# A change to a kernel

A Trainium2 kernel in raw Bass. Each change is traced through the code before it is run; then its result is given, and at the end why.

## The inputs

From the reference program:

~~~python
D_MODEL = 1024
BATCH = 1
SEQ = 512
DEPTH = 2
CHUNK = 64
Q_BLOCK = 128
ROPE_THETA = 10000.0
EPS = 1e-6
NEG_INF = -1e30
A_HEADS = 8
A_KV_HEADS = 2
A_HEAD_DIM = 64
A_WINDOW = 128
A_WIN_CHUNKS = A_WINDOW // CHUNK
MLA_HEADS = 8
MLA_Q_RANK = 256
MLA_KV_RANK = 128
MLA_NOPE = 64
MLA_ROPE = 32
MLA_V = 64
FOX_HEADS = 8
FOX_HEAD_DIM = 64
N_BRANCH = 3
BRANCH_WIDTH = 512
P_HEADS = 8
P_NKEYS = 128
P_EXPERTS = P_NKEYS * P_NKEYS
P_DKEY = 128
P_HALF = P_DKEY // 2
P_TOPK = 16
P_TOKEN_BLOCK = 128
IN_SIZES = (A_HEADS * A_HEAD_DIM, A_KV_HEADS * A_HEAD_DIM, A_KV_HEADS * A_HEAD_DIM,
            MLA_Q_RANK, MLA_KV_RANK, MLA_ROPE,
            FOX_HEADS * FOX_HEAD_DIM, FOX_HEADS * FOX_HEAD_DIM, FOX_HEADS * FOX_HEAD_DIM, FOX_HEADS,
            N_BRANCH * D_MODEL)
IN_COLS = sum(IN_SIZES)
kernel_name = "hybrid_chunk_causal_swa_mla_fox_peer"
~~~

The reference program's inputs, by name, type and shape:

~~~text
x: float32 [1, 512, 1024]
c: float32 [1, 1024]
w_ada: float32 [2, 1024, 6144]
b_ada: float32 [2, 6144]
norm1_g: float32 [2, 1024]
norm2_g: float32 [2, 1024]
w_in: float32 [2, 1024, 5800]
b_gate: float32 [2, 3072]
b_forget: float32 [2, 8]
swa_sink: float32 [2, 8]
swa_qnorm: float32 [2, 64]
swa_knorm: float32 [2, 64]
mla_q_norm: float32 [2, 256]
mla_w_q_up: float32 [2, 256, 768]
mla_kv_norm: float32 [2, 128]
mla_w_kv_up: float32 [2, 128, 1024]
mla_qnorm: float32 [2, 96]
mla_knorm: float32 [2, 96]
fox_qnorm: float32 [2, 64]
fox_knorm: float32 [2, 64]
w_branch: float32 [2, 3, 512, 1024]
w_out: float32 [2, 1024, 1024]
peer_w_q: float32 [2, 1024, 1024]
peer_sub_keys: float32 [2, 2, 128, 64]
peer_u: float32 [2, 16384, 1024]
peer_v: float32 [2, 16384, 1024]
~~~

## The kernel

This version passes the check below. Parts that the changes do not touch are left out, as marked.

~~~python
from contextlib import ExitStack
import numpy as np
import concourse.bass as bass
from concourse import mybir
F32 = mybir.dt.float32
F32R = mybir.dt.float32r
BF16 = mybir.dt.bfloat16
U32 = mybir.dt.uint32
ALU = mybir.AluOpType
ACT = mybir.ActivationFunctionType
AX = mybir.AxisListType
ds = bass.ds
# ... lines 13 to 31 left out
def ring(first, n):
    return [(first + i) % SLOTS for i in range(n)]
COLUMNS = {"query": 6, "select": 12, "route": 24, "rest": 8}
QUERY_TILES = 2
DOWN = 8
TILES = {
# ... lines 38 to 48 left out
    "rest": (1, [0, 1, 2, 3] * 2),
    "down": (KEYS // DOWN, [0, 1, 2, 3] * 2),
}
STAGES = ["ada", "norm1", "swa_kv", "swa", "mla_c", "mla", "fox", "gates", "w_out",
          "norm2", "query", "select", "route", "rest", "down",
          "picked", "early", "routed", "late", "summed"]
PHASES = ["ada", "norm1", "swa_kv", "swa", "mla_c", "mla", "fox", "gates", "w_out", "norm2", "experts"]
STEPS = {"ada": 2, "norm1": 1, "swa_kv": 1, "swa": PAIRS, "mla_c": 1, "mla": PAIRS, "fox": PAIRS,
         "gates": 4, "w_out": 2, "norm2": 1, "query": 4, "select": TT, "route": 2,
         "rest": 1, "down": KEYS // DOWN,
# ... lines 59 to 61 left out
for _name, _w in COLUMNS.items():
# ... lines 63 to 65 left out
EXPERT_STAGES = tuple(COLUMNS) + ("down",)
# ... lines 67 to 85 left out
    def __init__(self, sem, per_step, credit=8):
        self.sem = sem
# ... lines 88 to 94 left out
    def at(self, stage, layer, step, n):
        return layer * self.per_layer + step * self.per_step.get(stage, 0) + (self.base[stage] + n)
class Chain:
    def __init__(self, eng, own):
        self.eng, self.own = eng, own
    def begin(self, stage, layer, step, start=0):
# ... lines 101 to 109 left out
    def settle_for_search(self):
        self.settle()
        self.eng.sem_inc(self.held, 1)
# ... lines 113 to 121 left out
def build_trunk(nc, x_t, stream, vecs, consts, c_t, tab_u, tab_v, u_rows, v_rows, out_t, route_dram, act_dram, layers=LAYERS):
    stages = PHASES
    ctx = ExitStack()
    with ctx:
# ... lines 126 to 130 left out
        def signal(name, per_step, credit=8):
            signals.append(Signal(sem(name), per_step, credit))
            return signals[-1]
# ... lines 134 to 148 left out
        at = [0]
# ... lines 150 to 159 left out
        oT = [carve(4 * T, [4, T]) for _ in range(3)]
# ... lines 161 to 188 left out
        at[0] = shared
# ... lines 190 to 192 left out
        rest = carve(8 * 128, [8, 128])
# ... lines 194 to 202 left out
        at[0] = shared
        route = [carve(128 * TOKENS, [128, TOKENS]) for _ in range(2)]
# ... lines 205 to 226 left out
        u_parts = [sb("u_hi", [128, 4, 1024], F32R), sb("u_lo", [128, 4, 1024], F32R)]
# ... lines 228 to 252 left out
        tile_loaded = [signal(f"tile_loaded{s}", {n: 16 * k.count(s) for n, (_, k) in TILES.items()}, credit=0)
                       for s in range(SLOTS)]
        tile_used = signal("tile_used", {n: len(k) for n, (_, k) in TILES.items() if n not in EXPERT_STAGES}, credit=8)
        boundary = sem("boundary")
        held = sem("held")
# ... lines 258 to 260 left out
        stream_rstd = signal("stream_rstd", {"norm1": 1, "norm2": 1})
        stream_scaled = signal("stream_scaled", {"norm1": KT, "norm2": KT})
        tiles_n = {"swa_kv": 2, "swa": 1, "mla_c": 5, "mla": 5, "fox": 3}
        norms_n = {"swa_kv": 1, "swa": 1, "mla_c": 2, "mla": 4, "fox": 2}
        proj_ready = signal("proj_ready", {"mla_c": 1, "mla": 4, "swa": 1})
        proj_squared = signal("proj_squared", {"swa_kv": 1, "swa": 1, "mla_c": 3, "mla": 4, "fox": 2})
        proj_sums = signal("proj_sums", norms_n)
        sums_read = signal("sums_read", norms_n)
        proj_rstd = signal("proj_rstd", norms_n)
        proj_drained = signal("proj_drained", tiles_n)
        rotated = signal("rotated", {"swa_kv": 1, "swa": 1, "mla": 4})
        rotation_read = signal("rotation_read", {"swa_kv": 1, "swa": 1, "mla": 4})
        qk_ready = signal("qk_ready", {"swa": 1, "mla": 4, "swa_kv": 1})
        operands_installed = signal("operands_installed", {"swa": 1, "mla": 1, "fox": 1})
        values_installed = signal("values_installed", {"mla": 1, "fox": 1})
        U8 = {"swa": 8, "mla": 8, "fox": 8}
        scores_ready = signal("scores_ready", U8)
        max_ready = signal("max_ready", U8)
        probs_ready = signal("probs_ready", U8)
        probs_scaled = signal("probs_scaled", U8)
        probs_turned = signal("probs_turned", U8)
        turned_copied = signal("turned_copied", U8)
        unit_out = signal("unit_out", U8)
        pair_stored = signal("pair_stored", {"swa": 1, "mla": 1, "fox": 1})
        branch_ready = signal("branch_ready", {"gates": 3})
        bias_copied = signal("bias_copied", {"gates": 1})
        gate_h_hi_done = sem("gate_h_hi_done")
        gate_h_lo_done = sem("gate_h_lo_done")
        gate_hi_done = signal("gate_hi_done", {"gates": 6})
        gate_lo_done = signal("gate_lo_done", {"gates": 6})
        gate_open = signal("gate_open", {"gates": 6})
        branch_gated = signal("branch_gated", {"gates": 6})
        mixed = signal("mixed", {"w_out": 4})
# ... lines 294 to 300 stand in the diff
        key_scores = signal("key_scores", {"query": 2})
        key_scores_read = signal("key_scores_read", {"query": 2})
        pick_shifted = signal("pick_shifted", {"select": 1})
        pick_exp = signal("pick_exp", {"select": 1})
        picks_ready = signal("picks_ready", {"select": 3})
        picks_turned = signal("picks_turned", {"picked": 1})
        picks_copied = signal("picks_copied", {"picked": 1})
        Q = DENSE // 2 // 4
        QUADS = {}
        first = 0
        for n in range(COLUMNS["route"]):
            width = 0 if n >= 22 else 3 if n % 5 == 4 else 2
            QUADS[n] = list(range(first, first + width))
            first += width
        assert first == Q, first
        iota_placed = sem("iota_placed")
        onehots_i = signal("onehots_i", {"route": Q})
        onehots_g = signal("onehots_g", {"route": Q})
        route_product = signal("route_product", {"route": Q})
        route_copied = signal("route_copied", {"route": Q})
        route_stored = [Signal(sem(f"route_stored{b}"), {"route": 48}, credit=16) for b in range(2)]
        h_hi_done = sem("h_hi_done")
        h_lo_done = sem("h_lo_done")
        act_loaded = [signal(f"act_loaded{b}", {"down": 16}, credit=0) for b in range(2)]
        g_loaded = [signal(f"g_loaded{b}", {"down": 16}, credit=0) for b in range(2)]
        weighted = signal("weighted", {"down": DOWN})
        a_hi_done = signal("a_hi_done", {"down": DOWN})
        a_lo_done = signal("a_lo_done", {"down": DOWN})
        h_turned = sem("h_turned")
        rows_ready = sem("rows_ready")
        sparse_uses = {"early": 8, "routed": Q, "late": 8, "summed": 8}
        row_gathered = [signal(f"row_gathered{b}", {n: 16 * w // GATHERS for n, w in sparse_uses.items()}, credit=0)
                        for b in range(GATHERS)]
# ... lines 334 to 344 left out
        GATE_TILES = [0, 1, 3, 4, 6, 7]
        def enter(eng, stage, layer):
            eng.wait_ge(boundary, (layer * nstage + stages.index(stage)) * 4 + 1)
            eng.sem_inc(held, 1)
        def leave(eng):
            eng.drain().then_inc(boundary, 1)
        def tile(stage, layer, step, n):
            slots = TILES[stage][1]
            slot, turn = slots[n], slots[:n + 1].count(slots[n])
            loaded = tile_loaded[slot]
            return W[:, slot, :], loaded.sem, loaded.at(stage, layer, step, 16 * turn)
# ... lines 356 to 391 left out
        def column(stage, step, n):
            return step * COLUMNS[stage] + (FIRST_COLUMN[stage] + n - (QUERY_TILES if stage == "query" else 0))
        def gather_slot(k):
            return W[:, 4 + k % GATHERS, :] if k % GATHERS < 2 else gathered_rows[:, k % GATHERS - 2, :]
        def gather_place(k):
            for stage, first, steps, width in (("early", 0, 3, 8), ("routed", 24, 2, Q), ("late", 24 + 2 * Q, 1, 8),
                                               ("summed", SPARSE, 16, 8)):
                if k < first + steps * width:
                    return stage, (k - first) // width, (k - first) % width
# ... lines 401 to 405 left out
        def _(sp):
            sp.dma_start(C[:], consts).then_inc(consts_loaded, 16)
            sp.dma_start(xT[:], x_t).then_inc(x_loaded, 16)
            for b in range(2):
                sp.dma_start(spare[:, b, :], consts[:, 0:16]).then_inc(act_stored[b].sem, 16)
                sp.dma_start(spare[:, 2 + b, :], consts[:, 0:16]).then_inc(route_stored[b].sem, 16)
            with sp.Fori(0, layers) as layer:
                sp.dma_start(V[:], vecs[layer]).then_inc(vecs_loaded, 16)
                sp.dma_start(c_rows, c_t).then_inc(vecs_loaded, 16)
                tenant = {}
                count = 0
                for stage in [s for s in STAGES if s in TILES and s not in EXPERT_STAGES]:
                    steps, slots = TILES[stage]
                    before = [tenant[s] for s in slots if s in tenant]
                    if before:
                        sp.wait_ge(tile_used.sem, layer * tile_used.per_layer + (max(before) + 1))
                        sp.sem_inc(held, 1)
                    with sp.Fori(0, steps) as step:
                        for n, slot in enumerate(slots):
                            same = [i - len(slots) for i in range(len(slots)) if slots[i] == slot] + \
                                   [i for i in range(n) if slots[i] == slot]
                            if steps > 1 or same[-1] >= 0:
                                sp.wait_ge(tile_used.sem, tile_used.at(stage, layer, step, same[-1] + 1))
                            src = stream[layer * STREAM_TILES + step * len(slots) + (count + n)]
                            sp.dma_start(W[:, slot, :], src).then_inc(tile_loaded[slot].sem, 16)
                            tenant[slot] = tile_used.base[stage] + (steps - 1) * len(slots) + n
                    count += steps * len(slots)
                sp.wait_ge(tile_used.sem, layer * tile_used.per_layer + (max(tenant.values()) + 1))
                sp.sem_inc(held, 1)
                for stage in COLUMNS:
                    steps, slots = TILES[stage]
                    with sp.Fori(0, steps) as step:
                        for n, slot in enumerate(slots):
                            sp.wait_ge(col_lo.sem, col_lo.at(stage, layer, step, n + 1 - 4))
                            if is_query(stage, n):
                                src = stream[layer * STREAM_TILES + step * QUERY_TILES + (count + n)]
# ... lines 442 to 448 stand in the diff
                            sp.wait_ge(a_lo_done.sem, a_lo_done.at("down", layer, step, n + 4 - DOWN))
                            sp.dma_start(act_in[:, h].rearrange("p n t -> p (n t)"),
                                         act_dram[:, ds(step * (DOWN * DENSE) + n * DENSE, 4 * DENSE)]
# ... lines 452 to 464 stand in the diff
                    sp.wait_ge(act_stored[b].sem, act_stored[b].at("rest", layer, 0, 64))
                    sp.sem_inc(held, 1)
                load_down(15)
                sp.wait_ge(boundary, (layer + 1) * (nstage * 4) + 1)
                sp.sem_inc(held, 1)
            sp.dma_start(out_t, xT[:]).then_inc(out_stored, 16)
            sp.wait_ge(out_stored, 16)
        @block.tensor
        def _(pe):
            mm = nc.tensor.matmul
            def product3(out, w, a, first, last):
                mm(out, w[0], a[0], start=first, stop=False)
                mm(out, w[0], a[1], start=False, stop=False)
                return mm(out, w[1], a[0], start=False, stop=last)
            def load_wait(stage, layer, step, n):
                w, loaded, value = tile(stage, layer, step, n)
                pe.wait_ge(loaded, value)
                return w
            def project(out, w, act, width=128, off=0, pitch=128, kts=KT):
                for k in range(kts):
                    last = mm(out, w[:, k * pitch + off:k * pitch + off + width], act[:, k, :],
                              start=(k == 0), stop=(k == kts - 1))
                return last
            def release(stage, layer, step, m):
                pe.wait_ge(mod_summed.sem, mod_summed.at(stage, layer, step, m + 1))
                pe.sem_inc(tile_used.sem, 1)
            def stream_norm(stage, layer):
                enter(pe, stage, layer)
                for k in range(KT):
                    pe.wait_ge(squares.sem, squares.at(stage, layer, 0, k + 1))
                    mm(NS[:], cst("ones"), sq[:, k % 2, :], start=(k == 0), stop=(k == KT - 1)
                       ).then_inc(square_sums.sem, 1)
                leave(pe)
# ... lines 498 to 502 left out
            def norm_sums(stage, layer, step, u):
                tiles_, parts, _, _, _, ones, rot = norms(stage)[u]
                first = sum(len(x[0]) for x in norms(stage)[:u])
                for i, n in enumerate(tiles_):
                    pe.wait_ge(proj_squared.sem, proj_squared.at(stage, layer, step, first + i + 1))
                    if i == 0:
                        pe.wait_ge(sums_read.sem, sums_read.at(stage, layer, step, u))
                    last = mm(NS[0:parts, :], ones[0:parts, 0:parts], sq[0:parts, (first + i) % 2, :],
                              start=(i == 0), stop=(i == len(tiles_) - 1))
                last.then_inc(proj_sums.sem, 1)
            def norm_rotate(stage, layer, step, u):
                tiles_, parts, _, _, _, _, rot = norms(stage)[u]
# ... lines 515 to 627 left out
            def pairs(stage, layer):
                enter(pe, stage, layer)
                for _, part in prepare(stage, layer, 0, ("swa_kv", layer, 0, 2)):
# ... lines 631 to 637 left out
            with pe.Fori(0, layers) as layer:
# ... lines 639 to 673 left out
                if "gates" in stages:
                    enter(pe, "gates", layer)
                    pe.wait_ge(gate_h_lo_done, (layer + 1) * KT)
                    pe.sem_inc(held, 1)
# ... lines 678 to 702 left out
                if "experts" in stages:
                    enter(pe, "experts", layer)
                    def product(stage, step, n, first=False, quad=None):
                        pe.wait_ge(col_lo.sem, col_lo.at(stage, layer, step, n + 1))
# ... lines 707 to 711 left out
                        for k in range(KT):
                            if first:
                                pe.wait_ge(h_lo_done, layer * KT + (k + 1))
                                pe.sem_inc(held, 1)
                            last = product3(PS[6 + n % 2][:, 0:width],
                                            [u[:, u_buffer(stage, n), k * 128:(k + 1) * 128] for u in u_parts],
# ... lines 718 to 737 left out
                    def query(step, first=False):
                        for n in range(8):
                            product("query", step, n, first=first and n == 0)
                            if n in (2, 3):
                                score_keys(step, n - 2)
                    query(0, first=True)
                    with pe.Fori(1, STEPS["query"]) as step:
                        query(step)
                    def select(step, former=None):
                        for n in range(12):
                            product("select", step, n)
                            if n == 2 and former is not None:
                                turn_picks(former)
                    def turn_h():
                        pe.wait_ge(key_scores_read.sem, key_scores_read.at("query", layer, STEPS["query"] - 1, 2))
                        pe.sem_inc(held, 1)
                        for k in range(KT):
                            for p in range(2):
                                last = mm(pair[:, k * 128:(k + 1) * 128], h_parts[p][:, k, 0:SPARSE], ident_r[:],
                                          start=(p == 0), stop=(p == 1))
                        last.then_inc(h_turned, 1)
                    for n in range(12):
                        product("select", 0, n)
                        if n == 5:
                            turn_h()
                    select(1)
                    with pe.Fori(2, TT) as step:
                        select(step, step - 1)
                    def quad(step, q):
                        pe.wait_ge(onehots_i.sem, onehots_i.at("route", layer, step, q + 1))
                        pe.wait_ge(onehots_g.sem, onehots_g.at("route", layer, step, q + 1))
                        pe.wait_ge(route_copied.sem, route_copied.at("route", layer, step, q - 2))
                        for t in range(4):
                            last = mm(PS[q % 3][:, t * 128:(t + 1) * 128], oh_i[:, q % 4, t, :], oh_g[:, q % 4, t, :],
                                      start=True, stop=True)
                        last.then_inc(route_product.sem, 1)
                    turn_picks(TT - 1)
                    with pe.Fori(0, STEPS["route"]) as step:
                        for n in range(COLUMNS["route"]):
                            product("route", step, n, quad=quad)
                    for n in range(COLUMNS["rest"]):
# ... lines 779 to 785 stand in the diff
                                t0, d0 = i // 2 * 128, i % 2 * 512
                                if opens and i == 0:
                                    pe.wait_ge(route_copied.sem, route_copied.at("route", layer, STEPS["route"] - 1, Q))
                                    pe.sem_inc(held, 1)
                                if opens and i == 4:
                                    pe.wait_ge(col_read.sem, col_read.at("rest", layer, 0, 8))
                                    pe.sem_inc(held, 1)
                                last = product3(PS[bank][:], [a[:, j % 4, t0:t0 + 128] for a in a_parts],
                                                [v[:, j % 4, d0:d0 + 512] for v in u_parts], opens, ends)
                                if ends and i < 5:
                                    last.then_inc(y_ready, 1)
                            last.then_inc(col_done.sem, 1)
                    outputs(0, first=True)
                    with pe.Fori(1, STEPS["down"] - 1) as step:
                        outputs(step)
                    outputs(STEPS["down"] - 1, last_step=True)
                    pe.wait_ge(sparse_copied, layer + 1)
                    pe.sem_inc(held, 1)
                    for k in range(KT):
                        last = nc.tensor.transpose(pair[:, k * 128:(k + 1) * 128],
                                                   gathered_rows[:, 0, k * 128:(k + 1) * 128], cst("ident"))
                    last.then_inc(sparse_turned, 1)
                    for i, bank in enumerate(DENSE_BANKS):
                        pe.wait_ge(y_copied, layer * 6 + (i + 1))
                        pe.sem_inc(held, 1)
                        for c in range(4):
                            d0 = i % 2 * 512 + c * 128
                            last = nc.tensor.transpose(PS[bank][:, c * 128:(c + 1) * 128],
                                                       gathered_rows[:, 1 + i // 2, d0:d0 + 128], cst("ident"))
                        last.then_inc(y_turned, 1)
                    leave(pe)
        @block.scalar
        def _(act):
# ... lines 819 to 839 left out
            def squares_of(stage, layer, step, u):
                tiles_, parts, _, _, _, _, _ = norms(stage)[u]
                first = sum(len(x[0]) for x in norms(stage)[:u])
                for i, n in enumerate(tiles_):
                    square(stage, layer, step, n, parts, first + i)
            def log_mean(stage, layer, step, u):
                tiles_, parts, width, _, _, _, rot = norms(stage)[u]
# ... lines 847 to 863 left out
            def attention(stage, layer, step, beside=()):
# ... lines 865 to 880 left out
                for u in range(len(units) + 2):
# ... lines 882 to 885 left out
                    for _, part, n in [b for b in beside if b[0] == u]:
                        part(stage, layer, step + 1, n)
            def pairs(stage, layer):
                chain.begin(stage, layer, 0)
                for _, part, n in prepare(stage):
# ... lines 891 to 903 left out
            with act.Fori(0, layers) as layer:
# ... lines 905 to 911 left out
                for stage in ("swa_kv", "swa", "mla_c", "mla", "fox"):
# ... lines 913 to 917 left out
                    else:
# ... lines 919 to 923 left out
                        if stage == "mla_c":
# ... lines 925 to 927 left out
                            act.sem_inc(held, 1)
                        chain.end()
                    leave(act)
                if "gates" in stages:
# ... lines 932 to 934 left out
                    def lead_gate(step, g):
                        raw, loaded, value = tile("gates", layer, step, GATE_TILES[g])
# ... lines 937 to 939 left out
                        fn(gate_w[0][:, g % 2, :], raw, ACT.Copy).then_inc(gate_hi_done.sem, 1)
# ... lines 941 to 961 left out
                if "experts" in stages:
# ... lines 963 to 965 left out
                    def lead(stage, step, n):
                        raw, loaded, value = tile(stage, layer, step, n)
                        act.wait_ge(loaded, value)
                        act.wait_ge(col_done.sem, col_done.at(stage, layer, step, n - 3))
                        fn(u_parts[0][:, u_buffer(stage, n), :], raw, ACT.Copy).then_inc(col_hi.sem, 1)
# ... lines 971 to 986 left out
                    def columns(stage, step, first=False, former=None):
                        count = len(TILES[stage][1])
                        for n in range(count):
# ... lines 990 to 992 left out
                            elif stage == "query" and n < 2:
                                if not first:
# ... lines 995 to 999 left out
                    columns("query", 0, first=True)
# ... lines 1001 to 1021 left out
                    with act.Fori(0, STEPS["route"]) as step:
                        for n in range(COLUMNS["route"]):
# ... lines 1024 to 1027 left out
                    for n in range(COLUMNS["rest"]):
                        lead("rest", 0, n)
                        if n == 4:
                            act.wait_ge(row_used.sem, row_used.at("late", layer, 0, 8))
                            act.sem_inc(held, 1)
                            fn(dots, dots, ACT.Gelu).then_inc(sparse_gelu, 1)
                        read_column("rest", 0, n - 2)
                    def lead_down(step, j):
                        raw, loaded, value = tile("down", layer, step, j)
                        act.wait_ge(loaded, value)
                        act.wait_ge(col_done.sem, col_done.at("down", layer, step, j - 3))
                        fn(u_parts[0][:, j % 4, :], raw, ACT.Copy).then_inc(col_hi.sem, 1)
                    def round_weighted(step, j):
                        act.wait_ge(weighted.sem, weighted.at("down", layer, step, j + 1))
                        act.wait_ge(col_done.sem, col_done.at("down", layer, step, j - 3))
                        fn(a_parts[0][:, j % 4, :], act_in[:, j // 4, j % 4, :], ACT.Copy).then_inc(a_hi_done.sem, 1)
                    for n in range(2):
                        lead_down(0, n)
                        read_column("rest", 0, 6 + n)
                    for b in range(2):
                        act.wait_ge(route_stored[b].sem, route_stored[b].at("route", layer, STEPS["route"] - 1, 48))
                        act.sem_inc(held, 1)
                    def splits(step, last=False):
                        for j in range(DOWN):
                            if j + 2 < DOWN:
                                lead_down(step, j + 2)
                            elif not last:
                                lead_down(step + 1, j + 2 - DOWN)
                            round_weighted(step, j)
                    with act.Fori(0, STEPS["down"] - 1) as step:
                        splits(step)
                    splits(STEPS["down"] - 1, last=True)
                    act.wait_ge(row_used.sem, row_used.at("summed", layer, STEPS["summed"] - 1, 8))
                    act.sem_inc(held, 1)
                    for i, bank in enumerate(DENSE_BANKS):
                        if i < 5:
                            act.wait_ge(y_ready, layer * 5 + (i + 1))
                        else:
                            act.wait_ge(col_done.sem, col_done.at("down", layer, STEPS["down"] - 1, DOWN))
                        act.sem_inc(held, 1)
                        fn(gathered_rows[:, 1 + i // 2, i % 2 * 512:i % 2 * 512 + 512], PS[bank][:], ACT.Copy
                           ).then_inc(y_copied, 1)
                    for b in range(2):
                        act.wait_ge(act_stored[b].sem, act_stored[b].at("rest", layer, 0, 64))
                        act.sem_inc(held, 1)
                    leave(act)
        @block.gpsimd
        def _(pool):
# ... lines 1076 to 1079 left out
            with pool.Fori(0, layers) as layer:
                for stage in stages:
                    enter(pool, stage, layer)
                    if stage == "gates":
                        with pool.Fori(0, 4) as step:
                            for g in range(6):
                                pool.wait_ge(gate_hi_done.sem, gate_hi_done.at("gates", layer, step, g + 1))
                                raw, _, _ = tile("gates", layer, step, GATE_TILES[g])
                                nc.gpsimd.tensor_tensor(gate_w[1][:, g % 2, :], raw, gate_w[0][:, g % 2, :].bitcast(F32),
                                                        ALU.subtract).then_inc(gate_lo_done.sem, 1)
                    if stage == "experts":
                        def lower(part, step, n):
                            pool.wait_ge(col_hi.sem, col_hi.at(part, layer, step, n + 1))
                            raw, _, _ = tile(part, layer, step, n)
                            b = u_buffer(part, n)
                            nc.gpsimd.tensor_tensor(u_parts[1][:, b, :], raw, u_parts[0][:, b, :].bitcast(F32),
                                                    ALU.subtract).then_inc(col_lo.sem, 1)
                        def gather(k):
                            where, at_step, i = gather_place(k)
                            pool.wait_ge(row_used.sem, row_used.at(where, layer, at_step, i + 1 - GATHERS))
                            pool.sem_inc(held, 1)
                            nc.gpsimd.indirect_dma_start(
                                gather_slot(k), None, u_rows if k < SPARSE else v_rows,
                                bass.IndirectOffsetOnAxis(ap=row[:, k % SPARSE:k % SPARSE + 1], axis=0)
                            ).then_inc(row_gathered[k % GATHERS].sem, 16)
                        with pool.Fori(0, STEPS["query"]) as step:
                            for n in range(8):
                                lower("query", step, n)
                        for n in range(12):
                            lower("select", 0, n)
                        pool.wait_ge(rows_ready, (layer + 1) * 2)
                        pool.sem_inc(held, 1)
                        for step in range(1, TT):
                            for n in range(12):
                                lower("select", step, n)
                                if n < 8:
                                    gather(8 * (step - 1) + n)
                        upcoming = 24
                        for c in range(2 * COLUMNS["route"] + COLUMNS["rest"]):
                            if c < 2 * COLUMNS["route"]:
                                lower("route", c // COLUMNS["route"], c % COLUMNS["route"])
                            else:
                                lower("rest", 0, c - 2 * COLUMNS["route"])
                            for _ in range(4 if c == 0 else 2):
                                if upcoming < SPARSE + 6:
                                    gather(upcoming)
# ... lines 1126 to 1132 stand in the diff
                    leave(pool)
        @block.vector
        def _(dve):
            chain = Chain(dve, vector_chain)
            chain.held = held
            stt, tt, ts = nc.vector.scalar_tensor_tensor, nc.vector.tensor_tensor, nc.vector.tensor_scalar
            def modulation(stage, layer, step, n, m):
                w, loaded, value = tile(stage, layer, step, n)
                dve.wait_ge(loaded, value)
                dve.wait_ge(mod_summed.sem, mod_summed.at(stage, layer, step, m))
                stt(mod_product, w, 1.0, c_silu, ALU.mult, ALU.mult, accum_out=mod_sum[:, m:m + 1]
                    ).then_inc(mod_summed.sem, 1)
            def add_bias(stage, layer, step, first):
                dve.wait_ge(mod_summed.sem, mod_summed.at(stage, layer, step, KT))
                chunk = ds((step + first) * KT, KT)
                chain.link(tt(modT[:, chunk], mod_sum, V[:, chunk], ALU.add))
            def stream_norm(stage, layer):
                enter(dve, stage, layer)
                chain.begin(stage, layer, 0)
                n1 = stage == "norm1"
                g = gain[:, 0:KT] if n1 else gain[:, KT:2 * KT]
                sc = modT[:, KT:2 * KT] if n1 else modT[:, 4 * KT:5 * KT]
                chain.link(stt(g, sc, 1.0, vec("norm1" if n1 else "norm2"), ALU.add, ALU.mult))
                dve.wait_ge(stream_rstd.sem, stream_rstd.at(stage, layer, 0, 1))
                for k in range(KT):
                    stt(hT[:, k, :], xT[:, k, :], g[:, k:k + 1], rstd[:, 0, :], ALU.mult, ALU.mult
                        ).then_inc(stream_scaled.sem, 1)
                chain.end()
                leave(dve)
            def gain_and_rms(stage, layer, step, u):
                tiles_, parts, _, gains, dests, _, rot = norms(stage)[u]
                dve.wait_ge(proj_rstd.sem, proj_rstd.at(stage, layer, step, u + 1))
                for n, g, dst in zip(tiles_, gains, dests):
# ... lines 1166 to 1168 left out
            def rotation(stage, layer, step, u):
                tiles_, parts, _, _, dests, _, rot = norms(stage)[u]
# ... lines 1171 to 1173 left out
                chain.mark(tt(rope[0:parts, 0, :], qn[0:parts, u % 2, :], cst("cos_" + rot)[0:parts, :], ALU.mult))
                dve.wait_ge(rotated.sem, rotated.at(stage, layer, step, u + 1))
                tt(rope[0:parts, 1, :], P0[n % 2][0:parts, :], cst("sin_" + rot)[0:parts, :], ALU.mult
# ... lines 1177 to 1179 left out
                tt(dests[0][0:parts, :], rope[0:parts, 0, :], rope[0:parts, 1, :], ALU.add
# ... lines 1181 to 1216 left out
            def attention(stage, layer, step, o, beside=()):
# ... lines 1218 to 1229 left out
                def scale(u):
# ... lines 1231 to 1234 left out
                    if stage == "swa":
                        chain.link(tt(total, total, stat[:, 16 + u:17 + u], ALU.add))
# ... lines 1237 to 1240 left out
                for u in range(len(units) + 1):
                    if u < len(units):
                        maxi(u)
                        for _, part, n in [b for b in beside if b[0] == u]:
# ... lines 1245 to 1249 left out
                if beside:
                    install(stage, layer, step + 1)
                    for _, part, n in [b for b in beside if b[0] == len(units)]:
# ... lines 1253 to 1260 left out
            def pairs(stage, layer, o):
                links = PREPARE_LINKS[stage]
                chain.begin(stage, layer, 0)
                for _, part, n in prepare(stage):
# ... lines 1265 to 1278 left out
            with dve.Fori(0, layers) as layer:
                if "ada" in stages:
                    enter(dve, "ada", layer)
                    dve.wait_ge(cond_sigmoid, layer + 1)
                    tt(c_silu, c_rows, c_silu, ALU.mult).then_inc(cond_ready, 1)
                    dve.wait_ge(cond_ready, layer + 1)
                    dve.sem_inc(held, 1)
# ... lines 1286 to 1294 left out
                for stage in ("swa_kv", "swa", "mla_c", "mla", "fox"):
# ... lines 1296 to 1300 left out
                    else:
# ... lines 1302 to 1308 left out
                        if stage == "mla_c":
# ... lines 1310 to 1317 left out
                            chain.link(stt(fgt[0:8, 3, :], fgt[0:8, 0, :], 0.0, fgt[0:8, 2, :], ALU.min, ALU.subtract))
# ... lines 1319 to 1325 left out
                if "gates" in stages:
                    enter(dve, "gates", layer)
                    for k in range(KT):
                        dve.wait_ge(gate_h_hi_done, layer * KT + (k + 1))
                        tt(gate_h[1][:, k, :], hT[:, k, :], gate_h[0][:, k, :].bitcast(F32), ALU.subtract
                           ).then_inc(gate_h_lo_done, 1)
                    with dve.Fori(0, 4) as step:
# ... lines 1333 to 1335 left out
                        for g in range(6):
# ... lines 1337 to 1342 left out
                            tt(gated[:, g % 2, :], sig[:, g % 2, :], PS[2 + g % 2][:], ALU.mult).then_inc(branch_gated.sem, 1)
                            dve.wait_ge(branch_gated.sem, branch_gated.at("gates", layer, step, g + 1))
                            y = mixT[:, ds(2 * step + e, 1), :].rearrange("p a t -> p (a t)")
                            if i == 1:
                                chain.link(tt(gated[:, g % 2, :], gated[:, g % 2, :], gated[:, (g - 1) % 2, :], ALU.add))
                            if i == 2:
                                chain.link(tt(y, gated[:, g % 2, :], gated[:, (g - 1) % 2, :], ALU.add))
# ... lines 1350 to 1362 left out
                if "experts" in stages:
                    enter(dve, "experts", layer)
                    for k in range(KT):
                        dve.wait_ge(h_hi_done, layer * KT + (k + 1))
                        tt(h_parts[1][:, k, :], hT[:, k, :], h_parts[0][:, k, :].bitcast(F32), ALU.subtract
                           ).then_inc(h_lo_done, 1)
                    with dve.Fori(0, 4) as step:
                        chain.begin("query", layer, step)
                        for e in range(2):
# ... lines 1372 to 1375 left out
                            dve.sem_inc(held, 1)
                            for t, c in cells:
                                s, v, _ = cell(t, c)
                                chain.mark(nc.vector.max(v[:, 0:8], s))
                            chain.settle_for_search()
                            for n, (t, c) in enumerate(cells):
                                s, v, x = cell(t, c)
                                chain.mark(nc.vector.match_replace(rest[:, n, :], v[:, 0:8], s, LOWEST))
                                chain.mark(nc.vector.max_index(x[:, 0:8], v[:, 0:8], s))
                            chain.settle_for_search()
                            for n, (t, c) in enumerate(cells):
                                s, v, x = cell(t, c)
                                chain.mark(nc.vector.max(v[:, 8:16], rest[:, n, :]))
                            chain.settle_for_search()
                            for n, (t, c) in enumerate(cells):
                                s, v, x = cell(t, c)
                                chain.mark(nc.vector.max_index(x[:, 8:16], v[:, 8:16], rest[:, n, :]))
# ... lines 1393 to 1417 left out
                    def select(step, former=None, sparse=()):
# ... lines 1419 to 1421 left out
                        chain.link(tt(cand.rearrange("p h (a b) -> p h a b", a=16),
                                      sv[:, :, 0, :].unsqueeze(3).broadcast_to([128, HEADS, 16, 16]),
                                      sv[:, :, 1, :].unsqueeze(2).broadcast_to([128, HEADS, 16, 16]), ALU.add))
                        dve.sem_inc(held, 1)
# ... lines 1426 to 1440 left out
                        tt(top, top, esum[:, 1, :].unsqueeze(2).broadcast_to([128, HEADS, 16]), ALU.subtract
# ... lines 1442 to 1447 left out
                        for half in range(2):
                            chain.link(tt(onehot16, pos_f[:, half, :].unsqueeze(2).broadcast_to([128, 128, 16]),
                                          cst("iota")[:, 0:16].unsqueeze(1).broadcast_to([128, 128, 16]), ALU.is_equal))
                            o4 = onehot16.rearrange("p (h k) c -> p h k c", h=HEADS)
                            chain.link(tt(o4, o4, si[:, :, half, :].unsqueeze(2).broadcast_to([128, HEADS, 16, 16]),
# ... lines 1453 to 1459 left out
                        elif step == 0:
                            stt(row_f, pick[:, 0, :], float(KEYS), pick[:, 1, :], ALU.mult, ALU.add).then_inc(rows_ready, 1)
                            dve.wait_ge(rows_ready, layer * 2 + 1)
                            dve.sem_inc(held, 1)
# ... lines 1464 to 1469 left out
                        tt(pick[:, 2, :].rearrange("p (h k) -> p h k", h=HEADS), top,
# ... lines 1471 to 1474 left out
                    dve.sem_inc(held, 1)
                    nc.vector.tensor_copy(share, pick[:, 2, :]).then_inc(sparse_weights, 1)
                    dve.wait_ge(h_turned, layer + 1)
                    dve.sem_inc(held, 1)
# ... lines 1479 to 1481 left out
                    dve.sem_inc(held, 1)
                    for step in range(2):
                        for q in range(Q):
                            if step == 0 and q == 2:
                                copy_picks(TT - 1)
                                dve.wait_ge(picks_copied.sem, picks_copied.at("picked", layer, 2, 1))
                                dve.sem_inc(held, 1)
                            elif step == 0 and q == 0:
                                dve.wait_ge(picks_copied.sem, picks_copied.at("picked", layer, 1, 1))
                                dve.sem_inc(held, 1)
# ... lines 1492 to 1494 left out
                            tt(oh_i[:, q % 4], pickT[:, 0, four:four + 4].unsqueeze(2).broadcast_to([128, 4, 128]),
                               iota.unsqueeze(1).broadcast_to([128, 4, 128]), ALU.is_equal).then_inc(onehots_i.sem, 1)
                            for t in range(4):
                                last = ts(oh_g[:, q % 4, t, :], iota, pickT[:, 1, four + t:four + t + 1],
                                          pickT[:, 2, four + t:four + t + 1], ALU.is_equal, ALU.mult)
                            last.then_inc(onehots_g.sem, 1)
                            sparse_up(24 + Q * step + q)
                    for k in range(24 + 2 * Q, SPARSE):
                        sparse_up(k)
                    dve.wait_ge(row_used.sem, row_used.at("late", layer, 0, 8))
                    dve.sem_inc(held, 1)
                    nc.vector.memset(pair[:], 0.0).then_inc(sparse_weights, 1)
                    dve.wait_ge(sparse_gelu, layer + 1)
                    dve.sem_inc(held, 1)
                    tt(weight, dots, share, ALU.mult).then_inc(sparse_weights, 1)
                    dve.wait_ge(sparse_weights, (layer + 1) * 3)
                    dve.sem_inc(held, 1)
                    def sparse_down(step, j):
                        landed = row_gathered[j % GATHERS]
                        dve.wait_ge(landed.sem, landed.at("summed", layer, step, 16))
                        dve.wait_ge(row_used.sem, row_used.at("summed", layer, step, j))
                        stt(pair[:], gather_slot(j), weight[:, ds(step * 8 + j, 1)], pair[:], ALU.mult, ALU.add
                            ).then_inc(row_used.sem, 1)
                    def weigh(step, j):
                        h = j // 4
                        if j % 4 == 0:
                            dve.wait_ge(act_loaded[h].sem, act_loaded[h].at("down", layer, step, 16))
                            dve.wait_ge(g_loaded[h].sem, g_loaded[h].at("down", layer, step, 16))
                        a3 = act_in[:, h, j % 4, :].rearrange("p (g t) -> p g t", t=TOKENS)
                        tt(a3, a3, g_cur[:, h, :, (j % 4) * TOKENS:(j % 4 + 1) * TOKENS], ALU.mult).then_inc(weighted.sem, 1)
                    def split(step, last_step=False):
                        for j in range(DOWN):
                            a = act_in[:, j // 4, j % 4, :]
                            if j + 1 < DOWN:
# ... lines 1529 to 1534 stand in the diff
                               ).then_inc(a_lo_done.sem, 1)
                    weigh(0, 0)
                    with dve.Fori(0, STEPS["down"] - 1) as step:
                        split(step)
                    split(STEPS["down"] - 1, last_step=True)
                    dve.wait_ge(row_used.sem, row_used.at("summed", layer, STEPS["summed"] - 1, 8))
                    dve.sem_inc(held, 1)
                    nc.vector.tensor_copy(gathered_rows[:, 0, :], pair[:]).then_inc(sparse_copied, 1)
                    def add_output(k, t0, y):
                        x = xT[:, k, t0:t0 + 128]
                        stt(x, y, modT[:, 5 * KT + k:5 * KT + k + 1], x, ALU.mult, ALU.add)
                    dve.wait_ge(sparse_turned, layer + 1)
                    dve.sem_inc(held, 1)
                    for k in range(KT):
                        add_output(k, 0, pair[:, k * 128:(k + 1) * 128])
                    for i, bank in enumerate(DENSE_BANKS):
                        dve.wait_ge(y_turned, layer * 6 + (i + 1))
                        dve.sem_inc(held, 1)
                        for c in range(4):
                            add_output(i % 2 * 4 + c, SPARSE + i // 2 * 128, PS[bank][:, c * 128:(c + 1) * 128])
                    leave(dve)
    assert not MISCOUNTED, MISCOUNTED
def lay_constants():
    c = np.zeros((128, CONST_COLS), np.float32)
    def put(name, a):
        a = np.asarray(a, np.float32)
        c[:a.shape[0], CONST[name][0]:CONST[name][0] + a.shape[1]] = a
    put("ident", np.eye(128))
    b = np.zeros((128, 128))
    b[:64, :64] = b[64:, 64:] = 1
    put("block64", b)
    put("ones", np.ones((128, 128)))
# ... lines 1567 to 1696 left out
def build(nc, arrays, **options):
# ... lines 1698 to 1700 left out
    route = nc.dram_tensor("route_scratch", (128, DENSE // TOKENS, 128 * TOKENS), F32, kind="Internal").ap()
# ... lines 1702 to 1704 left out
~~~

## The check

Each version is built for the chip and then run in the instruction-level simulator with its race detector on. The run must end, and the outputs must be finite and agree with the reference within bounds. A version can fail by a data race, a semaphore race, a deadlock, NaN or inf, wrong values, a read of memory that it has not written, or a refusal by the build. The simulator fills memory that was never written with NaN and refuses most reads of bytes that still belong to an earlier tile. The race detector takes semaphore waits and drains, with what follows from them, as order. Queue order serves between TensorE's matmuls and transposes, except in the row-tile case below; on another engine it does not order a compute instruction's write after an earlier compute instruction's read, whatever the distance. It also counts as data races, when nothing orders them, two engines on one PSUM bank and 32-partition quadrant, reads included; two matmuls from different row tiles of one tiling mode into one bank and quadrant; and two Pool instructions in which different Q7 cores both read or both write the same 16 partitions, the cores being counted from each operand's start partition. A wait on an engine's compute instruction covers its earlier compute instructions. Most reads of SBUF or PSUM bytes last written under another tensor's name are refused, padding included.

## Change 1, to the kernel above

~~~diff
--- before.py
+++ after.py
@@ -294,7 +294,8 @@
         per_column = {n: len(TILES[n][1]) for n in COLUMNS}
         per_tile = {n: len(TILES[n][1]) for n in EXPERT_STAGES}
         col_hi = signal("col_hi", per_tile)
-        col_lo = signal("col_lo", per_tile)
+        col_lo = signal("col_lo", per_column)
+        v_lo_done = signal("v_lo_done", {"down": DOWN})
         col_done = signal("col_done", per_tile)
         col_read = signal("col_read", per_column)
         act_stored = [Signal(sem(f"act_stored{b}"), {n: 8 * w for n, w in COLUMNS.items()}, credit=16) for b in range(2)]
@@ -442,7 +443,7 @@
                             else:
                                 src = tab_u[layer * KEYS + column(stage, step, n)]
                             sp.dma_start(W[:, slot, :], src).then_inc(tile_loaded[slot].sem, 16)
-                def load_down(step):
+                def load_down(step, first=False):
                     for n, slot in enumerate(TILES["down"][1]):
                         h = n // 4
                         if n % 4 == 0:
@@ -452,13 +453,16 @@
                                          ).then_inc(act_loaded[h].sem, 16)
                             sp.dma_start(g_cur[:, h], route_dram[:, :, ds(step * (DOWN * TOKENS) + n * TOKENS, 4 * TOKENS)]
                                          ).then_inc(g_loaded[h].sem, 16)
-                        sp.wait_ge(col_lo.sem, col_lo.at("down", layer, step, n + 1 - 4))
+                        if first and n < 4:
+                            sp.wait_ge(col_lo.sem, col_lo.at("rest", layer, 0, COLUMNS["rest"] + n + 1 - 4))
+                        else:
+                            sp.wait_ge(v_lo_done.sem, v_lo_done.at("down", layer, step, n + 1 - 4))
                         sp.dma_start(W[:, slot, :], tab_v[layer * KEYS + step * DOWN + n]).then_inc(tile_loaded[slot].sem, 16)
                 for b in range(2):
                     sp.wait_ge(route_stored[b].sem, route_stored[b].at("route", layer, STEPS["route"] - 1, 48))
                     sp.wait_ge(act_stored[b].sem, act_stored[b].at("rest", layer, 0, 0))
                     sp.sem_inc(held, 1)
-                load_down(0)
+                load_down(0, first=True)
                 with sp.Fori(1, 15) as step:
                     load_down(step)
                 for b in range(2):
@@ -779,7 +783,7 @@
                         product("rest", 0, n)
                     def outputs(step, first=False, last_step=False):
                         for j in range(DOWN):
-                            pe.wait_ge(col_lo.sem, col_lo.at("down", layer, step, j + 1))
+                            pe.wait_ge(v_lo_done.sem, v_lo_done.at("down", layer, step, j + 1))
                             pe.wait_ge(a_lo_done.sem, a_lo_done.at("down", layer, step, j + 1))
                             opens, ends = first and j == 0, last_step and j == DOWN - 1
                             for i, bank in enumerate(DENSE_BANKS):
@@ -1126,7 +1130,6 @@
                                     upcoming += 1
                         assert upcoming == SPARSE + 6
                         for j in range(KEYS):
-                            lower("down", j // DOWN, j % DOWN)
                             if upcoming < 2 * SPARSE:
                                 gather(upcoming)
                                 upcoming += 1
@@ -1529,6 +1532,10 @@
                                 weigh(step, j + 1)
                             elif not last_step:
                                 weigh(step + 1, 0)
+                            dve.wait_ge(col_hi.sem, col_hi.at("down", layer, step, j + 1))
+                            raw, _, _ = tile("down", layer, step, j)
+                            tt(u_parts[1][:, j % 4, :], raw, u_parts[0][:, j % 4, :].bitcast(F32), ALU.subtract
+                               ).then_inc(v_lo_done.sem, 1)
                             sparse_down(step, j)
                             dve.wait_ge(a_hi_done.sem, a_hi_done.at("down", layer, step, j + 1))
                             tt(a_parts[1][:, j % 4, :], a, a_parts[0][:, j % 4, :].bitcast(F32), ALU.subtract
~~~

### Trace

1. Hunks in order.
   - Signals: `col_lo` is built from `per_column` instead of `per_tile`, and `v_lo_done` is added with 8 per "down" step.
   - SP: `load_down` gets `first`. Tiles 0..3 of step 0 wait on `col_lo` of "rest"; all others wait on `v_lo_done`. `load_down(0, first=True)` is called.
   - TensorE: `outputs` waits on `v_lo_done` instead of `col_lo`.
   - Pool: `lower("down", ...)` is removed and the gathers stay.
   - VectorE: `split` gains a wait on `col_hi`, a read of the W slot and of `u_parts[0][:, j % 4]`, a write of `u_parts[1][:, j % 4]`, and an increment of `v_lo_done`.

2. Counts of `col_lo`. Per layer Pool now gives 4*8 for "query", 12 for each "select" step, 24 for each of two "route" steps and 8 for "rest". `per_column` names the widths of these same four stages, and `at` adds `layer * self.per_layer`. Both drop "down" together, so layer 1 begins where layer 0 stops. Does a printed wait still ask for `col_lo.at("down", ...)`? The three that stood there (SP, TensorE, Pool's increment) are all replaced or removed. `product` is called only for column stages.

3. First loads of "down". For n = 0..3 the wait is `col_lo.at("rest", layer, 0, 8 + n + 1 - 4)`, which is 5, 6, 7, 8. The slots of "rest" are `[0, 1, 2, 3] * 2`, so slot n was last filled by rest tile n+4. Its Pool read is the (n+5)th increment, a match. ScalarE's read of that tile precedes it, since Pool waited for `col_hi`. The old "down" values -3..0 named the same increments.

4. Later loads. Step 0, n = 4 waits for count 1: down tile 0 lowered, slot 0. Step 0, n = 7 waits for 4. Step 1, n = 0 waits for 8+1-4 = 5, the reader of step 0 tile 4, slot 0. Step 15, n = 7 waits for 120+4 = 124, tile 123, slot 3. The VectorE read follows its `col_hi` wait, so the ScalarE read of the slot is covered as well. The call at step 15 takes the same formula.

5. Who orders the new write to `u_parts[1][:, j % 4]`? VectorE waits for `col_hi.at("down", layer, step, j + 1)`. ScalarE gives that in `lead_down` after `col_done ... j - 3`, meaning TensorE has finished column j-4, the previous reader of the buffer. For j = 0 of step 0 the count is -3, that is rest column 4 finished. Pool's last write of that buffer was read by TensorE behind a `col_lo` wait, so the Pool-to-VectorE write order is carried by `col_lo`, then `col_done`, then `col_hi`. The body of `u_buffer` is left out; the old Pool code wrote through it for "down" while TensorE read `j % 4`, so the index for "down" is `j % 4`. From j = 4 on, VectorE's own earlier write to the buffer is ordered through `v_lo_done`, TensorE, `col_done` and ScalarE.

6. Reads of the new operands. `raw` was landed by DMA under ScalarE's `act.wait_ge(loaded, value)`, and the value reaches VectorE through `col_hi`. `u_parts[0]` was written by the instruction that increments `col_hi`. Its overwrite is `lead_down` of tile j+4, which waits for `col_done` j+1; TensorE reached that after `v_lo_done` j+1. TensorE's read of `u_parts[0]` is covered because `v_lo_done` follows `col_hi`. The Trainium skill's VectorE page warns that a same-engine read-after-write needs a semaphore; none of the neighbours (`weigh`, `sparse_down`, the `a_parts` split) reads or writes the W slot or `u_parts`, so that warning has no target here.

7. Can the longer VectorE chain close a cycle? Take j = 0, step 0. VectorE waits for `col_hi` 1. ScalarE gives `lead_down(0, 0)` before the splits, needing tile 0 (rest count 5 on Pool) and rest column 4. Pool's gathers up to 133 between the rest columns need only row uses up to 125, all made by `sparse_up` before the splits. No dependence returns to `split`.

8. Middle trip, index j. `col_hi` j+1 was issued by ScalarE at iteration j-2, needing `weighted` up to j-2, which VectorE has given. Then `a_hi_done` j+1 needs ScalarE past `lead_down` of j+2. That needs tile j+2, whose SP wait is `v_lo_done` j-1, and `col_done` j-1, whose TensorE waits are `v_lo_done` j-1 and `a_lo_done` j-1. VectorE completed all of those at its iteration j-2. The lowering of j is issued before the `a_hi_done` wait, so nothing later is demanded.

9. Group edges. At j = 3, `weigh(step, 4)` needs `act_loaded[1]`. SP issues it at n = 4 before that tile's `v_lo_done` wait, with `a_lo_done` count 0 of the step, and n = 3 needs `v_lo_done` count 0 (or rest count 8). At j = 7, `weigh(step + 1, 0)` needs SP past n = 7, count 4, given at j = 3, and `a_lo_done` count 4, also from j = 3. Before step 15 SP waits for `act_stored`, fed by rest columns that ScalarE read before the splits. The last trip has `last_step=True`: no next weigh, and `lead_down` for 6 and 7 was given at j = 4 and 5. All edges stay acyclic.

10. Pool without `lower`. Did the removed `col_hi` wait pace the gathers? `gather` keeps its own wait, `row_used ... i + 1 - GATHERS`. The landing count of 16 per step in `sparse_down` fixes GATHERS at 8. Gather 134 takes buffer 6 and needs late use 126, index 7 of "summed" minus 8, count -1. Gather 255 needs use 247. The 122 gathers still fit the 128 trips, and `row_gathered` has one transfer in flight per buffer.

11. Layer edge. VectorE's last read of W precedes `leave(dve)`, a drain that increments `boundary`, and SP waits for all four engines before layer 1. `v_lo_done` rises by 16*8 = 128 per layer and matches `per_layer`. Its credit comes from the `signals` list in lines left out, through the same helper as `col_lo`. The negative counts of `col_lo` at the next "query" name completed increments.

12. Legality. A VectorE `tensor_tensor` subtract with two fp32 SBUF inputs starting at partition 0 and an F32R SBUF output has the form already used for `a_parts` and `h_parts`. VectorE may write SBUF by the Trainium skill's SBUF page. No buffer is added, only one semaphore. The difference computed is the same.

13. Weighing. The riskiest new access is the VectorE write of `u_parts[1][:, j % 4]` against TensorE's reads of column j-4, closed by `act.wait_ge(col_done.sem, col_done.at("down", layer, step, j - 3))` ahead of `col_hi`. The first four loads and the wait cycle close by count. The remaining doubt is the left-out credit and semaphore code. The forecast is a pass.

Verdict before the run: it passes the check (chance of passing: 93 in 100).

### Result

The version passed the check. It also gave the right result on a Trainium2 chip.

## Why change 1 passed

A near version failed with a semaphore race:

~~~text
SemaphoreRace: DVE (I-16936) increments semaphore 150:col_lo from 144 to 145 and is not ordered after SP (I-17436)'s wait for it >= 143, which can be met by Pool (I-12044) (incremented it to 143) and also by this update: on hardware the wait may pass after either.
~~~

From that version to this one (the hunks that bear on the fault; one other is left out):

~~~diff
--- before.py
+++ after.py
@@ -295,5 +295,6 @@
         per_tile = {n: len(TILES[n][1]) for n in EXPERT_STAGES}
         col_hi = signal("col_hi", per_tile)
-        col_lo = signal("col_lo", per_tile)
+        col_lo = signal("col_lo", per_column)
+        v_lo_done = signal("v_lo_done", {"down": DOWN})
         col_done = signal("col_done", per_tile)
         col_read = signal("col_read", per_column)
@@ -443,5 +444,5 @@
                                 src = tab_u[layer * KEYS + column(stage, step, n)]
                             sp.dma_start(W[:, slot, :], src).then_inc(tile_loaded[slot].sem, 16)
-                def load_down(step):
+                def load_down(step, first=False):
                     for n, slot in enumerate(TILES["down"][1]):
                         h = n // 4
@@ -453,5 +454,8 @@
                             sp.dma_start(g_cur[:, h], route_dram[:, :, ds(step * (DOWN * TOKENS) + n * TOKENS, 4 * TOKENS)]
                                          ).then_inc(g_loaded[h].sem, 16)
-                        sp.wait_ge(col_lo.sem, col_lo.at("down", layer, step, n + 1 - 4))
+                        if first and n < 4:
+                            sp.wait_ge(col_lo.sem, col_lo.at("rest", layer, 0, COLUMNS["rest"] + n + 1 - 4))
+                        else:
+                            sp.wait_ge(v_lo_done.sem, v_lo_done.at("down", layer, step, n + 1 - 4))
                         sp.dma_start(W[:, slot, :], tab_v[layer * KEYS + step * DOWN + n]).then_inc(tile_loaded[slot].sem, 16)
                 for b in range(2):
@@ -459,5 +463,5 @@
                     sp.wait_ge(act_stored[b].sem, act_stored[b].at("rest", layer, 0, 0))
                     sp.sem_inc(held, 1)
-                load_down(0)
+                load_down(0, first=True)
                 with sp.Fori(1, 15) as step:
                     load_down(step)
@@ -780,5 +784,5 @@
                     def outputs(step, first=False, last_step=False):
                         for j in range(DOWN):
-                            pe.wait_ge(col_lo.sem, col_lo.at("down", layer, step, j + 1))
+                            pe.wait_ge(v_lo_done.sem, v_lo_done.at("down", layer, step, j + 1))
                             pe.wait_ge(a_lo_done.sem, a_lo_done.at("down", layer, step, j + 1))
                             opens, ends = first and j == 0, last_step and j == DOWN - 1
@@ -1534,5 +1536,5 @@
                             raw, _, _ = tile("down", layer, step, j)
                             tt(u_parts[1][:, j % 4, :], raw, u_parts[0][:, j % 4, :].bitcast(F32), ALU.subtract
-                               ).then_inc(col_lo.sem, 1)
+                               ).then_inc(v_lo_done.sem, 1)
                             sparse_down(step, j)
                             dve.wait_ge(a_hi_done.sem, a_hi_done.at("down", layer, step, j + 1))
~~~

The easiest break was the handover of the lowering from Pool to VectorE at the end of "rest". In layer 0 "rest" brings `col_lo` to 8 (credit) + 32 + 48 + 48 + 8 = 144, so the message's 144 to 145 is VectorE's first "down" increment, and SP's wait for 143 is tile n = 2 of `load_down(0)`, since 144 + 2 + 1 - 4 = 143 and the waits of "rest" end at 140.

In the near version VectorE used `.then_inc(col_lo.sem, 1)` as well. Its first increment follows `col_hi`, which ScalarE gives after `col_done` of rest column index 4 and, in program order, after `read_column("rest", 0, 5)`, whose body is left out. The printed wait proves five rest columns lowered, and a read of column 5 would prove six; neither proves the seven that the wait for 143 stands for. VectorE's increment could therefore stand in for a missing Pool one, and SP could reload slot 2 while Pool still reads rest tile 6. That interleaving was not run.

Here `.then_inc(v_lo_done.sem, 1)` leaves Pool the only producer of `col_lo`, and apart from the credit VectorE is the only producer of `v_lo_done`. `col_lo.at("rest", layer, 0, COLUMNS["rest"] + n + 1 - 4)` keeps the first four reloads on Pool's counts 5 to 8, and all later reloads and TensorE's `outputs` wait on VectorE's counts. The deciding rule, that different unordered increments must not be able to meet one wait, comes from the message; the counts come from the code.

The trace in hindsight. The forecast was right. Step 3 decided the handover: waits 5, 6, 7, 8 of "rest" match Pool's reads of slots 0 to 3. Steps 2 and 4 to 9 recount correctly. The trace never asked whether unordered increments of two engines could meet one wait, the fault that the near version shows.

Step 10 is false in "index 7 of "summed" minus 8": `gather_place(134)` gives index 6, and 6 + 1 - 8 = -1; its count and conclusion stand.

Step 5 rested on the left-out body of `u_buffer`, and steps 11 and 13 on left-out credit code. The pass settles those doubts for the simulator, and the right chip result agrees.

To carry over. When part of a counted stream of work moves to another engine, check that no wait on its semaphore can be met by an increment of one engine or, in its place, by an unordered one of the other, and that waits at the handover still count the old engine's last reads.
